# A change to a kernel

A Trainium2 kernel in Tile. Each change is traced through the code before it is run; then its result is given, and at the end why.

## The inputs

From the reference program:

~~~python
D_MODEL = 2048
BATCH = 1
SEQ = 512
DEPTH = 1
CHUNK = 64
D_MIX = D_MODEL
D_REC = D_MIX // 2
REC_BLOCKS = 8
REC_BLOCK_W = D_REC // REC_BLOCKS
CONV_W = 4
LRU_C = 8.0
D_ATT = D_MIX - D_REC
HEAD_DIM = 128
N_HEADS = D_ATT // HEAD_DIM
Q_BLOCK = 128
D_FF = -(-8 * D_MODEL // (3 * 256)) * 256
D_IN = 2 * D_REC + 3 * D_ATT + N_HEADS
EPS = 1e-6
kernel_name = "hymba_rglru_fox_adaln_block"
_drawn_inputs = setup_inputs
def setup_inputs(seed: int = 0) -> dict:
    key = jax.random.key(seed)
    ks = jax.random.split(key, 24)
    f32 = jnp.float32
    nrm = lambda k, shape, s: jax.random.normal(k, shape, f32) * s
    a0 = jax.random.uniform(ks[10], (DEPTH, D_REC), f32, 0.9, 0.999)
    return {
        'x': jax.random.normal(ks[0], (BATCH, SEQ, D_MODEL), f32),
        'c': jax.random.normal(ks[1], (BATCH, D_MODEL), f32),
        'w_ada': nrm(ks[2], (DEPTH, D_MODEL, 6 * D_MODEL), 0.5 * D_MODEL ** -0.5),
        'b_ada': nrm(ks[3], (DEPTH, 6 * D_MODEL), 0.02),
        'g_mix': 1.0 + nrm(ks[4], (DEPTH, D_MODEL), 0.02),
        'w_in': nrm(ks[5], (DEPTH, D_MODEL, D_IN), D_MODEL ** -0.5),
        'conv_w': nrm(ks[6], (DEPTH, CONV_W, D_REC), CONV_W ** -0.5),
        'conv_b': nrm(ks[7], (DEPTH, D_REC), 0.02),
        'w_gate_a': nrm(ks[8], (DEPTH, REC_BLOCKS, REC_BLOCK_W, REC_BLOCK_W), REC_BLOCK_W ** -0.5),
        'b_gate_a': nrm(ks[9], (DEPTH, D_REC), 0.02),
        'w_gate_x': nrm(ks[11], (DEPTH, REC_BLOCKS, REC_BLOCK_W, REC_BLOCK_W), REC_BLOCK_W ** -0.5),
        'b_gate_x': nrm(ks[12], (DEPTH, D_REC), 0.02),
        'lru_logit': jnp.log(a0) - jnp.log1p(-a0),
        'b_forget': 2.0 + nrm(ks[13], (DEPTH, N_HEADS), 0.5),
        'g_q': 1.0 + nrm(ks[14], (DEPTH, HEAD_DIM), 0.02),
        'g_k': 1.0 + nrm(ks[15], (DEPTH, HEAD_DIM), 0.02),
        'g_out_rec': 1.0 + nrm(ks[16], (DEPTH, D_REC), 0.02),
        'g_out_att': 1.0 + nrm(ks[17], (DEPTH, D_ATT), 0.02),
        'w_out': nrm(ks[18], (DEPTH, D_MIX, D_MODEL), D_MIX ** -0.5),
        'g_ffn': 1.0 + nrm(ks[19], (DEPTH, D_MODEL), 0.02),
        'w_up': nrm(ks[20], (DEPTH, D_MODEL, 2 * D_FF), D_MODEL ** -0.5),
        'w_down': nrm(ks[21], (DEPTH, D_FF, D_MODEL), D_FF ** -0.5),
    }
def setup_inputs(seed=0):
    import zlib
    import numpy as np
    out = dict(_drawn_inputs(seed))
    spreads = {}
    factors = {'g_mix': 8.0,
     'conv_b': 5.128,
     'b_gate_a': 25.655,
     'b_gate_x': 24.035,
     'g_q': 8.0,
     'g_k': 8.0,
     'g_out_rec': 25.243,
     'g_out_att': 24.831,
     'g_ffn': 8.0}
    for name, (base, spread) in spreads.items():
        noise = np.random.default_rng([zlib.crc32(name.encode()), seed]).standard_normal(out[name].shape)
        drawn = base * np.exp(spread * noise) if base else spread * noise
        out[name] = __import__('jax').numpy.asarray(drawn.astype(out[name].dtype))
    for name, factor in factors.items():
        out[name] = (out[name] * factor).astype(out[name].dtype)
    return out
~~~

## The kernel

This version passes the check below. Parts that the changes do not touch are left out, as marked.

~~~python
from contextlib import ExitStack
import concourse.bass as bass
import concourse.tile as tile
from concourse import mybir
from concourse.masks import make_identity
from concourse._compat import with_exitstack
F32 = mybir.dt.float32
F32R = mybir.dt.float32r
AF = mybir.ActivationFunctionType
ALU = mybir.AluOpType
AX = mybir.AxisListType
P = 128
D = 2048
S = 512
KT = D // P
NT = S // P
D_REC = 1024
NB = 8
NH = 8
DFF = 5632
FT = DFF // P
EPS = 1e-6
LRU_C = 8.0
GELU_C = 0.044715
GELU_S = 0.7978845608028654
HEAD_DIM = 128
NEG = -1.0e30
SH1, SC1, GT1, SH2, SC2, GT2 = range(6)
V_BADA, V_GMIX, V_GFFN = 0, 96, 112
V_CW, V_CB, V_BA, V_BX, V_LAM, V_GREC, V_GATT, V_GQ, V_GK = 128, 160, 168, 176, 184, 192, 200, 208, 209
NVEC = 210
AHEAD = 2000
RAW = 2
EVAC = 2500
MIX_STEPS = (12, 13, 14, 15)
FORGET_STEP = 4
MIXREC_STEPS = (1, 4)
R1STEP = (7, 9)
T_STEPS = ((10, 11, 13, 15), (0, 4, 9, 15))
YR0_AHEAD = 80
CARRY = (0, 0, 1, 1, 1, 3, 6)
WO_ADA = 5
H_ADA = (3, 4, 7, 10, 14)
HS_STEPS = (6, 7, 8, 9)
ADA_LATE = -300
SPILL_LATE = -900
PARTS = [24, 20]
HS = S // 2
NP = KT // 2
STD = 2
def R(ap):
    return ap.bitcast(F32R)
@with_exitstack
def block_kernel(ctx, tc, xT, crow, adaT, vecs, bfr, w1, wyr, wqkv0, wqkv, wgate, wout, wup0, wups, wdown, outT):
    nc = tc.nc
    PSUM = bass.MemoryType.PSUM
    cp = ctx.enter_context(tc.tile_pool(name="cp", bufs=1))
    wp = ctx.enter_context(tc.tile_pool(name="wp", bufs=3))
    ap_ = ctx.enter_context(tc.tile_pool(name="ap", bufs=2))
    pgp = ctx.enter_context(tc.tile_pool(name="pgp", bufs=1))
    sp = ctx.enter_context(tc.tile_pool(name="sp", bufs=4))
    psa = ctx.enter_context(tc.tile_pool(name="psa", bufs=4, space=PSUM))
    psm = ctx.enter_context(tc.tile_pool(name="psm", bufs=4, space=PSUM))
    drp = ctx.enter_context(tc.tile_pool(name="drp", bufs=1, space=bass.MemoryType.DRAM))
    TAGS = {"h": 32, "b": 16, "c": 16, "d": 4}
    def page(name, tag, shape=None):
        return pgp.tile(shape or [P, S], F32, tag=tag, name=name, bufs=TAGS[tag])
    def acc(name):
        return psa.tile([P, S], F32, tag="acc", name=name)
    def misc(name):
        return psm.tile([P, S], F32, tag="misc", name=name, bufs=3)
    def rgp(name):
        return psm.tile([P, S], F32, tag="rg", name=name, bufs=1)
    def small(w, name, bufs=4):
        return sp.tile([P, w], F32, tag=f"s{w}_{bufs}", name=name, bufs=bufs)
    c_b = cp.tile([P, D], F32, name="c_b")
    vec = cp.tile([P, NVEC], F32, name="vec")
    with tc.high_priority(offset=100000):
        cr = wp.tile([P, 2048], F32, tag="raw", name="cr", bufs=RAW)
        nc.sync.dma_start(out=cr[:1, 1024:2048], in_=crow[:, 1024:2048])
        nc.sync.dma_start(out=c_b[:, :1024], in_=crow[:, :1024].broadcast_to([P, 1024]))
        one = cp.tile([P, P], F32, name="ones")
        nc.vector.memset(one, 1.0)
        nc.scalar.activation(c_b[:, :1024], c_b[:, :1024], AF.Silu)
        for q in (2, 3):
            cs = slice(q * 512, (q + 1) * 512)
            pc = acc(f"cps{q}")
            nc.tensor.matmul(pc, lhsT=one[:1, :], rhs=cr[:1, cs], start=True, stop=True)
            nc.scalar.activation(c_b[:, cs], pc, AF.Silu)
        nc.sync.dma_start(out=vec, in_=vecs)
    ident = cp.tile([P, P], F32, name="ident")
    make_identity(nc, ident)
    ones = one
    mhalf = cp.tile([P, 8], F32, name="mhalf")
    nc.gpsimd.memset(mhalf, -0.5)
    dmask = cp.tile([P, P], F32, name="dmask")
# ... lines 97 to 99 left out
    ident_r = cp.tile([P, P], F32, name="ident_r")
    dmask_r = cp.tile([P, P], F32, name="dmask_r")
    nc.scalar.activation(R(ident_r), ident, AF.Copy)
    nc.scalar.activation(R(dmask_r), dmask, AF.Copy)
    triu = cp.tile([P, P], F32, name="triu")
    nc.gpsimd.affine_select(out=triu, in_=ones, pattern=[[1, P]], compare_op=ALU.is_ge,
                            fill=0.0, base=0, channel_multiplier=-1)
    bfb = cp.tile([P, NH], F32, name="bfb")
    nc.sync.dma_start(out=bfb, in_=bfr.broadcast_to([P, NH]))
    def vcol(base, i=0):
        return vec[:, base + i:base + i + 1]
    ada_acc = [cp.tile([P, 2, KT], F32, name=f"ada_acc{j}") for j in range(6)]
    mods = [cp.tile([P, KT], F32, name=f"mod{j}") for j in range(6)]
    def ada_block(j, i):
        for hf in range(2):
            t = ap_.tile([P, 1024], F32, tag="ada", name=f"ada{j}_{i}_{hf}")
            nc.sync.dma_start(out=t, in_=adaT[j * KT + i, :, hf * 1024:(hf + 1) * 1024])
            cs = c_b[:, hf * 1024:(hf + 1) * 1024]
            ac = ada_acc[j][:, hf, i:i + 1]
            nc.vector.scalar_tensor_tensor(out=t, in0=t, scalar=1.0, in1=cs, op0=ALU.mult, op1=ALU.mult, accum_out=ac)
    def ada_fast(j, i):
        for hf in range(2):
            cs = slice(hf * 1024, (hf + 1) * 1024)
            if hf:
                t = pgp.tile([P, 1024], F32, tag="qk", name=f"adf{j}_{i}", bufs=2)
            else:
                t = ap_.tile([P, 1024], F32, tag="ada", name=f"ada{j}_{i}")
            nc.sync.dma_start(out=t, in_=adaT[j * KT + i, :, cs])
            nc.vector.scalar_tensor_tensor(out=t, in0=t, scalar=1.0, in1=c_b[:, cs],
                                           op0=ALU.mult, op1=ALU.mult, accum_out=ada_acc[j][:, hf, i:i + 1])
    def ada_fin(j):
        nc.vector.tensor_add(mods[j], ada_acc[j][:, 0, :], ada_acc[j][:, 1, :])
        nc.vector.tensor_add(mods[j], mods[j], vec[:, V_BADA + j * KT:V_BADA + (j + 1) * KT])
    pending = []
    tail_lo = []
    def ada_some(n):
        with tc.high_priority(offset=ADA_LATE), tc.issue_after(tail_lo[-1]):
            for _ in range(n):
                if pending:
                    pending.pop(0)()
    def queue_ada(j, fin=None):
        for i in range(KT):
            pending.append(lambda j=j, i=i: ada_block(j, i))
        last = pending.pop()
        def tail():
            last()
            ada_fin(j)
            if fin:
                fin()
        pending.append(tail)
    def split_to(src, name, tag):
        hi, lo = page(name + "h", tag), page(name + "l", tag)
        nc.scalar.activation(R(hi), src, AF.Copy)
        nc.vector.tensor_sub(R(lo), src, hi)
        return hi, lo
    def wsplit(raw_ap, n, name):
        hi = wp.tile([P, 1024], F32, tag="whi", name=name + "h")
        lo = wp.tile([P, 1024], F32, tag="wlo", name=name + "l")
        nc.scalar.activation(R(hi[:, :n]), raw_ap, AF.Copy)
        tail_lo.append(nc.vector.tensor_sub(R(lo[:, :n]), raw_ap, hi[:, :n]).ins)
        return hi, lo
    def mm(ps, l, r, start, stop):
        nc.tensor.matmul(ps, lhsT=R(l), rhs=R(r), start=start, stop=stop)
    def stream(src, kts, width, name, raw_hook=None, ahead=AHEAD):
        for q in range(len(kts) // 4):
            with tc.high_priority(offset=ahead):
                raw = wp.tile([P, 2048], F32, tag="raw", name=f"{name}r{q}", bufs=RAW)
                nc.sync.dma_start(out=raw[:, :4 * width], in_=src[kts[q * 4] // 4])
            if raw_hook:
                raw_hook(q, raw)
            for hf in range(2):
                with tc.high_priority(offset=ahead):
                    hi, lo = wsplit(raw[:, hf * 2 * width:(hf + 1) * 2 * width], 2 * width, f"{name}{q}_{hf}")
                for k2 in range(2):
                    yield kts[q * 4 + hf * 2 + k2], hi[:, k2 * width:(k2 + 1) * width], lo[:, k2 * width:(k2 + 1) * width]
    def fm_group(src, kts, act, name, width=512, ps=None, hooks=None, **kw):
        nf = width // P
        if ps is None:
            ps = [acc(f"{name}p{f}") for f in range(nf)]
        for n, (kt, hi, lo) in enumerate(stream(src, kts, width, name, **kw)):
            ah, al = act[kt]
            for f in range(nf):
                fs = slice(f * P, (f + 1) * P)
                st, en = n == 0, n == len(kts) - 1
                mm(ps[f], hi[:, fs], ah, st, False)
                mm(ps[f], hi[:, fs], al, False, False)
                mm(ps[f], lo[:, fs], ah, False, en)
            for fn in hooks.get(n, ()) if hooks else ():
                fn()
        return ps
    def tm_group(src, act, name, width, hooks=None, **kw):
        ps = [acc(f"{name}p{t}") for t in range(NT)]
        for n, (kt, hi, lo) in enumerate(stream(src, list(range(KT)), width, name, **kw)):
            ah, al = act[kt]
            for t in range(NT):
                ts = slice(t * P, (t + 1) * P)
                st, en = n == 0, n == KT - 1
                mm(ps[t][:, :width], ah[:, ts], hi, st, False)
                mm(ps[t][:, :width], ah[:, ts], lo, False, False)
                mm(ps[t][:, :width], al[:, ts], hi, False, en)
            for fn in hooks.get(n, ()) if hooks else ():
                fn()
        return ps
    def rms_rstd(ssum, out, n, inv=None):
        nc.gpsimd.tensor_scalar(out=out, in0=ssum, scalar1=1.0 / n, scalar2=EPS, op0=ALU.mult, op1=ALU.add)
        if inv is not None:
            nc.gpsimd.tensor_copy(out=inv, in_=out)
        nc.gpsimd.tensor_tensor(out, out, mhalf[:, :out.shape[-1]], ALU.pow)
        if inv is not None:
            nc.gpsimd.tensor_mul(inv, inv, out)
    def rstd_parts(ssq, n, name, inv=None, times=None, bank=None):
        tok = small(NT, name + "t")
        bank = bank or rgp
        def sums():
            ps = bank(name + "a")
            for t in range(NT):
                nc.tensor.matmul(ps[:, t:t + 1], lhsT=ssq[:, t * P:(t + 1) * P], rhs=ones[:, 0:1], start=True, stop=True)
            nc.vector.tensor_copy(out=tok, in_=ps[:, :NT])
            rms_rstd(tok, tok, n, inv)
            if times is not None:
                nc.gpsimd.tensor_mul(tok, tok, times)
        def spread():
            pb = bank(name + "b")
            for t in range(NT):
                nc.tensor.matmul(pb[:, t * P:(t + 1) * P], lhsT=tok[:, t:t + 1].broadcast_to([P, P]), rhs=ident,
                                 start=True, stop=True)
            out = cp.tile([P, S], F32, name=name, tag="rstd_b", bufs=2)
            nc.scalar.activation(out, pb, AF.Copy)
            return out
        return sums, spread
    def rstd_bcast(*a, **kw):
        sums, spread = rstd_parts(*a, **kw)
        sums()
        return spread()
    def square_acc(ssq, src, first, name, tag):
        if first:
            nc.scalar.activation(ssq, src, AF.Square)
        else:
            sq = page(name, tag)
            nc.scalar.activation(sq, src, AF.Square)
            nc.vector.tensor_add(ssq, ssq, sq)
    def log1p_exp(dst, z, w, name):
        e = small(w, name + "e", 2)
        s = small(w, name + "s", 2)
        q = small(w, name + "q", 2)
        nc.scalar.activation(e, z, AF.Abs)
        nc.scalar.activation(e, e, AF.Exp, scale=-1.0)
        nc.vector.tensor_scalar_add(s, e, 2.0)
        nc.vector.reciprocal(s, s)
        nc.vector.tensor_mul(s, s, e)
        nc.vector.tensor_mul(q, s, s)
        nc.vector.tensor_scalar(out=dst, in0=q, scalar1=2.0 / 15.0, scalar2=2.0 / 13.0, op0=ALU.mult, op1=ALU.add)
        for k in (11, 9, 7, 5, 3, 1):
            nc.vector.tensor_mul(dst, dst, q)
            nc.vector.tensor_scalar_add(dst, dst, 2.0 / k)
        nc.vector.tensor_mul(dst, dst, s)
    ssq_x = cp.tile([P, S], F32, name="ssq_x", tag="ssq", bufs=2)
    bg = cp.tile([P, KT], F32, name="bg")
    nc.vector.tensor_scalar_add(bg, vec[:, V_BADA + SC1 * KT:V_BADA + (SC1 + 1) * KT], 1.0)
    def load_x(kt, name):
        t = ap_.tile([P, S], F32, tag="x", name=f"{name}{kt}", bufs=2)
        nc.sync.dma_start(out=t, in_=xT[kt])
        return t
    A = []
# ... lines 264 to 266 left out
    def w1_loads(kt):
        ada_fast(SC1, kt)
        xt = page(f"x{kt}", "b")
        nc.sync.dma_start(out=xt, in_=xT[kt])
        xs.append(xt)
        raws = [page(f"w1r{kt}_{i}", "d") for i in range(2)]
        for i in range(2):
            nc.sync.dma_start(out=raws[i], in_=w1[kt][:, i * 512:(i + 1) * 512])
        return xt, raws
    for kt in range(KT):
# ... lines 277 to 281 left out
        a = cp.tile([P, 1], F32, name=f"A{kt}")
        nc.vector.scalar_tensor_tensor(out=a, in0=ada_acc[SC1][:, 0, kt:kt + 1], scalar=ada_acc[SC1][:, 1, kt:kt + 1],
                                       in1=bg[:, kt:kt + 1], op0=ALU.add, op1=ALU.add)
        nc.vector.tensor_mul(a, a, vcol(V_GMIX, kt))
        A.append(a)
        h, l = page(f"hph{kt}", "h"), page(f"hpl{kt}", "h")
        nc.scalar.activation(R(h), xt, AF.Copy, scale=a)
        nc.vector.scalar_tensor_tensor(out=R(l), in0=xt, scalar=a, in1=h, op0=ALU.mult, op1=ALU.subtract)
        hp.append((h, l))
        wh = wp.tile([P, 1024], F32, tag="whi", name=f"w1h{kt}")
        wl = wp.tile([P, 1024], F32, tag="wlo", name=f"w1l{kt}")
# ... lines 293 to 297 left out
        for f in range(8):
            fs = slice(f * P, (f + 1) * P)
            mm(w1ps[f], wh[:, fs], h, kt == 0, False)
            mm(w1ps[f], wh[:, fs], l, False, False)
            mm(w1ps[f], wl[:, fs], h, False, kt == KT - 1)
    xr = [None] * 8
    for f in (4, 5, 6, 7, 0, 1, 2, 3):
        t = page(f"xr{f}", "c")
        if f % 2:
            nc.vector.tensor_copy(out=t, in_=w1ps[f])
        else:
            nc.scalar.activation(t, w1ps[f], AF.Copy)
        xd = drp.tile([P, S], F32, name=f"xrd{f}")
        with tc.high_priority(offset=SPILL_LATE):
            nc.sync.dma_start(out=xd, in_=t)
        xr[f] = xd
    rstd_x = rstd_bcast(ssq_x, D, "rstd_x", bank=acc)
    hs_ = []
    sh1 = []
    def make_h(kt):
        s1 = cp.tile([P, 1], F32, name=f"sh1_{kt}")
        nc.vector.scalar_tensor_tensor(out=s1, in0=ada_acc[SH1][:, 0, kt:kt + 1], scalar=ada_acc[SH1][:, 1, kt:kt + 1],
                                       in1=vcol(V_BADA + SH1 * KT, kt), op0=ALU.add, op1=ALU.add)
        sh1.append(s1)
        t = xs[kt]
        nc.vector.scalar_tensor_tensor(out=t, in0=t, scalar=A[kt], in1=rstd_x, op0=ALU.mult, op1=ALU.mult)
        h, l = page(f"hh{kt}", "h"), page(f"hl{kt}", "h")
        nc.scalar.activation(R(h), t, AF.Identity, bias=s1)
        nc.vector.scalar_tensor_tensor(out=R(l), in0=t, scalar=s1, in1=h, op0=ALU.add, op1=ALU.subtract)
        hs_.append((h, l))
    def sh1_block(kt):
        ada_fast(SH1, kt)
        make_h(kt)
    hk0 = {}
    for kt in range(10):
        hk0.setdefault(kt * 8 // 5, []).append(lambda kt=kt: sh1_block(kt))
    yr0 = fm_group(wyr[0], list(range(KT)), hp, "yr0", hooks=hk0, ahead=YR0_AHEAD,
                   ps=[misc(f"yr0p{f}") for f in range(3)] + [rgp("yr0p3")])
    yr = []
    for f in range(4):
        t = page(f"yr{f}", "c")
        nc.vector.tensor_mul(t, yr0[f], rstd_x)
        yd = drp.tile([P, S], F32, name=f"yrd{f}")
        with tc.high_priority(offset=SPILL_LATE):
            nc.sync.dma_start(out=yd, in_=t)
        yr.append(yd)
    queue_ada(GT1)
    queue_ada(SC2)
    queue_ada(SH2)
    queue_ada(GT2)
    def add(hooks, n, *fns):
        hooks.setdefault(n, []).extend(fns)
        return hooks
    def ada1():
        ada_some(1)
    cum = cp.tile([P, NT, NH], F32, name="cum")
    cum_d = drp.tile([NT * NH, P], F32, name="cum_d")
    y_att = [None] * NH
    ssq_att = None
    def forget(ps):
        z = cp.tile([P, NT * NH], F32, name="z")
        z3 = z.rearrange("p (t h) -> p t h", t=NT)
        for t in range(NT):
            nc.vector.tensor_add(z3[:, t, :], ps[t][:, 384:392], bfb)
        def rest():
            lf = cp.tile([P, NT * NH], F32, name="lf")
            log1p_exp(lf, z, NT * NH, "lf")
            nc.vector.scalar_tensor_tensor(out=lf, in0=z, scalar=0.0, in1=lf, op0=ALU.min, op1=ALU.subtract)
            pc = rgp("pc")
            nc.tensor.matmul(pc[:, 0:32], lhsT=triu, rhs=lf, start=True, stop=True)
            nc.tensor.matmul(pc[:, 32:64], lhsT=ones, rhs=lf, start=True, stop=True)
            tot = cp.tile([P, 2, 32], F32, name="tot")
            nc.vector.tensor_copy(out=tot.rearrange("p a b -> p (a b)"), in_=pc[:, 0:64])
            cumf = cum.rearrange("p t h -> p (t h)")
            nc.vector.tensor_copy(out=cumf[:, 0:8], in_=tot[:, 0, 0:8])
            run = tot[:, 1, 0:8]
            for t in range(1, NT):
                nc.vector.tensor_add(cumf[:, t * 8:(t + 1) * 8], tot[:, 0, t * 8:(t + 1) * 8], run)
                if t < NT - 1:
                    nc.vector.tensor_add(tot[:, 1, t * 8:(t + 1) * 8], tot[:, 1, t * 8:(t + 1) * 8], run)
                    run = tot[:, 1, t * 8:(t + 1) * 8]
            pt = rgp("pt")
            nc.tensor.transpose(out=pt[:32, :P], in_=cumf, identity=ident)
            ct = cp.tile([P, P], F32, name="ct")
            nc.vector.tensor_copy(out=ct[:32, :], in_=pt[:32, :P])
            nc.sync.dma_start(out=cum_d, in_=ct[:32, :])
        return rest
    cum_v = cum_d.rearrange("(t h) p -> h t p", h=NH)
    gqs = cp.tile([P, 1], F32, name="gqs")
    nc.vector.tensor_scalar_mul(gqs, vcol(V_GQ), HEAD_DIM ** -0.5)
    def head_evac(h, ps):
        qk = pgp.tile([P, NT, 2 * P], F32, tag="qk", name=f"qk{h}", bufs=2)
        v = page(f"v{h}", "d", [P, NT, P])
        for t in range(NT):
            if t % 2:
                nc.vector.tensor_copy(out=qk[:, t, :], in_=ps[t][:, 0:256])
            else:
                nc.scalar.activation(qk[:, t, :], ps[t][:, 0:256], AF.Copy)
            nc.scalar.activation(v[:, t, :], ps[t][:, 256:384], AF.Copy)
        return qk[:, :, 0:P], qk[:, :, P:2 * P], v
    def attention(h, q, k, v):
        st = {}
        def stats():
            ss = small(8, f"ss{h}")
            for a, z in ((0, q), (1, k)):
                sq = page(f"sq{h}_{a}", "b", [P, NT, P])
                nc.scalar.activation(sq, z, AF.Square)
                nc.vector.tensor_reduce(out=ss[:, 4 * a:4 * a + 4], in_=sq, axis=AX.X, op=ALU.add)
            rms_rstd(ss, ss, HEAD_DIM)
            for a, z in ((0, q), (1, k)):
                nc.vector.tensor_tensor(z, z, ss[:, 4 * a:4 * a + 4].unsqueeze(2).broadcast_to([P, NT, P]), ALU.mult)
        def qk_t():
            qkT = []
            for a, z, g in ((0, q, gqs), (1, k, vcol(V_GK))):
                pt = misc(f"qkt{h}_{a}")
                for t in range(NT):
                    nc.tensor.transpose(out=pt[:, t * P:(t + 1) * P], in_=z[:, t, :], identity=ident)
                zt = page(f"qkT{h}_{a}", "b")
                nc.scalar.activation(zt, pt, AF.Copy, scale=g)
                qkT.append(zt)
            st["qk"] = qkT
            cb = ap_.tile([P, NT, P], F32, tag="cb", name=f"cb{h}", bufs=1)
            nc.sync.dma_start(out=cb, in_=cum_v[h:h + 1].broadcast_to([P, NT, P]))
            cbf = cb.rearrange("p t d -> p (t d)")
            st["p"] = []
            for b in range(NT):
                n = (b + 1) * P
                bt = page(f"bt{h}_{b}", "b")
                nc.scalar.activation(bt[:, :n], cbf[:, :n], AF.Identity, scale=-1.0, bias=cum[:, b, h:h + 1])
                st["p"].append(bt)
        def score(b):
            qT, kT = st["qk"]
            n = (b + 1) * P
            bs = slice(b * P, n)
            ps = misc(f"s{h}_{b}")
            nc.tensor.matmul(ps[:, :n], lhsT=qT[:, bs], rhs=kT[:, :n], start=True, stop=False)
            mm(ps[:, bs], ident_r, dmask_r, False, True)
            p = st["p"][b]
            nm, sm = small(1, f"nm{h}_{b}"), small(1, f"sm{h}_{b}")
# ... lines 437 to 441 left out
        def pt_(kb):
            pt = misc(f"pt{h}_{kb}")
            ks = slice(kb * P, (kb + 1) * P)
            for b in range(kb, NT):
                nc.tensor.transpose(out=pt[:, b * P:(b + 1) * P], in_=st["p"][b][:, ks], identity=ident)
            qs = slice(kb * P, S)
            pT = page(f"pT{h}_{kb}", "b")
            nc.scalar.activation(pT[:, qs], pt[:, qs], AF.Copy)
            st[kb] = pT
        def pv(kb):
# ... lines 452 to 454 left out
            qs = slice(kb * P, S)
            nc.tensor.matmul(po[:, qs], lhsT=v[:, kb, :], rhs=st[kb][:, qs], start=kb == 0, stop=kb == NT - 1)
            if kb == NT - 1:
                if h == NH - 1:
                    y = pgp.tile([P, 1024], F32, tag="qk", name=f"ya{h}", bufs=2)[:, :S]
                else:
                    y = page(f"ya{h}", "b")
                nc.scalar.activation(y, po, AF.Copy)
                square_acc(ssq_att, y, h == 0, f"sqa{h}", "b")
                if h == NH - 1:
                    y_att[h] = y
                else:
                    y_att[h] = drp.tile([P, S], F32, name=f"yad{h}")
                    nc.sync.dma_start(out=y_att[h], in_=y)
        L = lambda f, *a: (lambda: f(*a))
        return [L(stats), L(qk_t), L(score, 0), L(score, 1), L(score, 2), L(score, 3),
                L(pt_, 0), L(pt_, 1), L(pv, 0), L(pt_, 2), L(pv, 1), L(pt_, 3), L(pv, 2), L(pv, 3)]
    spn = cp.tile([P, NB], F32, name="spn")
    zl = cp.tile([P, NB], F32, name="zl")
    hs = [None] * NB
    def gelu2(y, name, tag):
        w = page(name, tag)
        nc.scalar.activation(w, y, AF.Square)
        nc.vector.scalar_tensor_tensor(out=w, in0=w, scalar=1.0 / GELU_C, in1=y, op0=ALU.add, op1=ALU.mult)
        nc.scalar.activation(w, w, AF.Tanh, scale=GELU_C * GELU_S)
        nc.vector.scalar_tensor_tensor(out=w, in0=w, scalar=1.0, in1=y, op0=ALU.add, op1=ALU.mult)
        return w
    nc.vector.tensor_scalar_mul(zl, vec[:, V_LAM:V_LAM + NB], -1.0)
    def make_spn():
        log1p_exp(spn, zl, NB, "spn")
        nc.vector.scalar_tensor_tensor(out=spn, in0=zl, scalar=0.0, in1=spn, op0=ALU.max, op1=ALU.add)
        nc.vector.tensor_scalar_mul(spn, spn, -LRU_C)
    bin_ = cp.tile([P, 12], F32, name="bin")
    ba = []
    def bias_in(kt):
        if kt == 0:
            ba.extend(page(f"ba{j}", "c") for j in range(3))
        for j, sd in enumerate((w1[kt][:, :512], w1[kt][:, 512:],
                                wyr[0][kt // 4][:, (kt % 4) * 512:(kt % 4 + 1) * 512])):
            src = ap_.tile([P, S], F32, tag="x", name=f"bw{kt}_{j}", bufs=2)
            nc.sync.dma_start(out=src, in_=sd)
            s1 = sh1[kt]
            if kt == 0:
                nc.vector.tensor_scalar_mul(ba[j], src, s1)
            else:
                nc.vector.scalar_tensor_tensor(out=ba[j], in0=src, scalar=s1, in1=ba[j], op0=ALU.mult, op1=ALU.add)
    def bias_sum():
        ps = rgp("binp")
        for f in range(12):
            nc.tensor.matmul(ps[:, f:f + 1], lhsT=ba[f // 4][:, (f % 4) * P:(f % 4 + 1) * P], rhs=ones[:, 0:1],
                             start=True, stop=True)
        nc.vector.tensor_copy(out=bin_, in_=ps[:, :12])
    def rec_pair(ns):
        X, U, GP, RG, IG, last = {}, {}, {}, {}, {}, {}
        PG = []
        def conv(n):
            x = page(f"xrl{n}", "c")
            nc.sync.dma_start(out=x, in_=xr[n])
            X[n] = x
            nc.vector.tensor_mul(x, x, rstd_x)
            nc.scalar.activation(x, x, AF.Identity, bias=bin_[:, n:n + 1])
            u = page(f"u{n}", "c")
            nc.scalar.activation(u, x, AF.Identity, scale=vcol(V_CW, n * 4 + 3), bias=vcol(V_CB, n))
            for j in (1, 2, 3):
                nc.vector.scalar_tensor_tensor(out=u[:, j:], in0=x[:, :S - j], scalar=vcol(V_CW, n * 4 + 3 - j),
                                               in1=u[:, j:], op0=ALU.mult, op1=ALU.add)
            U[n] = u
            gw = page(f"gw{n}", "c", [P, 256])
            nc.sync.dma_start(out=gw, in_=wgate[n])
            GP[n] = gw
        def gate(n, a):
            ps = rgp(f"gp{n}_{a}") if len(PG) == 3 else misc(f"gp{n}_{a}")
            cs = slice(a * P, (a + 1) * P)
            nc.tensor.matmul(ps, lhsT=GP[n][:, cs], rhs=U[n], start=True, stop=True)
            PG.append(ps)
        def gates():
            for n in ns:
                for a in range(2):
                    g = page(f"g{n}_{a}", "c")
                    last["sig"] = nc.scalar.activation(g, PG.pop(0), AF.Sigmoid, bias=vcol(V_BA + a * NB, n))
                    (RG, IG)[a][n] = g
            with tc.issue_after(last["sig"].ins):
                for n in ns:
                    nc.scalar.activation(X[n], RG[n], AF.Tanh, scale=spn[:, n:n + 1])
                for n in ns:
                    last["exp"] = nc.scalar.activation(RG[n], RG[n], AF.Exp, scale=spn[:, n:n + 1])
            for n in ns:
                nc.vector.tensor_mul(IG[n], IG[n], U[n])
            for n in ns:
                nc.vector.tensor_mul(U[n], RG[n], RG[n])
                nc.vector.scalar_tensor_tensor(out=X[n], in0=U[n], scalar=1.0, in1=X[n], op0=ALU.add, op1=ALU.mult)
        def scan():
            with tc.issue_after(last["exp"].ins):
                for n in ns:
                    nc.scalar.activation(X[n], X[n], AF.Sqrt, scale=-1.0)
            for n in ns:
                nc.vector.tensor_mul(IG[n], IG[n], X[n])
            for n in ns:
                nc.vector.tensor_tensor_scan(out=U[n], data0=RG[n], data1=IG[n], initial=0.0, op0=ALU.mult, op1=ALU.add)
                hs[n] = U[n]
        def finish():
            for n in ns:
                if n < 4:
                    yl = page(f"yrl{n}", "c")
                    nc.sync.dma_start(out=yl, in_=yr[n])
                    nc.scalar.activation(yl, yl, AF.Identity, bias=bin_[:, 8 + n:9 + n])
                    rec_out(n, gelu2(yl, f"ge{n}", "c"))
                else:
                    hs[n] = drp.tile([P, S], F32, name=f"hsd{n}")
                    nc.sync.dma_start(out=hs[n], in_=U[n])
        L = lambda f, *a: (lambda: f(*a))
        n0, n1 = ns
        return [L(conv, n0), L(conv, n1), L(gate, n0, 0), L(gate, n0, 1), L(gate, n1, 0), L(gate, n1, 1), L(gates), L(scan), L(finish)]
    ssq_att = cp.tile([P, S], F32, name="ssq_att", tag="ssq", bufs=2)
    ssq_rec = cp.tile([P, S], F32, name="ssq_rec", tag="ssq", bufs=2)
    def rec_out(n, g):
        y = hs[n]
        nc.vector.scalar_tensor_tensor(out=y, in0=g, scalar=0.5, in1=y, op0=ALU.mult, op1=ALU.mult)
        square_acc(ssq_rec, y, n == 0, f"sqr{n}", "c")
        if n < 4:
            hs[n] = drp.tile([P, S], F32, name=f"yrecd{n}")
            nc.sync.dma_start(out=hs[n], in_=y)
        else:
            hs[n] = y
    ATT_STEPS = (None, 6, 8, 8, 9, 9, 12, 12, 13, 13, 14, 14, 15, 15)
    LAST_STEPS = (None, 3, 5, 5, 6, 6, 9, 9, 10, 10, 13, 13, 13, 13)
    REC_STEPS = (4, 8)
    carry = []
    hk0 = {}
    for i in range(6):
        add(hk0, i * 2, lambda i=i: sh1_block(10 + i))
    ps = tm_group(wqkv0, hs_, "h0", 392, hooks=hk0)
    frest = None
    for h in range(NH):
        with tc.high_priority(offset=EVAC):
            ev = head_evac(h, ps)
        if h == 0:
            frest = forget(ps)
            make_spn()
        att = attention(h, *ev)
        att[0]()
        hk = {}
        for n, f in zip(CARRY, carry):
            add(hk, n, f)
        carry = []
        if h == 0:
            add(hk, FORGET_STEP, frest)
        for n, f in zip((ATT_STEPS if h < NH - 1 else LAST_STEPS)[1:], att[1:]):
            add(hk, n, f)
        if h < 2:
            for kt in range(8):
                add(hk, kt * 2, lambda kt=kt + 8 * h: bias_in(kt))
        if h == 2:
            add(hk, 1, bias_sum)
        if 2 <= h < 6:
            rp = rec_pair((2 * h - 4, 2 * h - 3))
            for n, f in zip(REC_STEPS, rp):
                add(hk, n, f)
            carry = rp[len(REC_STEPS):]
        if h >= 2:
            for n in H_ADA:
                add(hk, n, ada1)
        if h < NH - 1:
            ps = tm_group(wqkv[h], hs_, f"h{h + 1}", 384, hooks=hk)
    add(hk, 8, ada1)
    att_rms = cp.tile([P, NT], F32, name="att_rms")
    mix = [None] * KT
    def reload(src, name):
        t = ap_.tile([P, S], F32, tag="x", name=name, bufs=2)
        nc.sync.dma_start(out=t, in_=src)
        return t
    def mix_att(i):
        y = reload(y_att[i], f"yal{i}") if i < NH - 1 else y_att[i]
        h, l = page(f"mx{8 + i}h", "b"), page(f"mx{8 + i}l", "b")
        g = vcol(V_GATT, i)
        nc.scalar.activation(R(h), y, AF.Copy, scale=g)
        nc.vector.scalar_tensor_tensor(out=R(l), in0=y, scalar=g, in1=h, op0=ALU.mult, op1=ALU.subtract)
        mix[8 + i] = (h, l)
    def load_hs(n):
        t = page(f"hsl{n}", "c")
        nc.sync.dma_start(out=t, in_=hs[n])
        hs[n] = t
    for i in range(4):
        add(hk, HS_STEPS[i], lambda i=i: load_hs(4 + i))
        add(hk, MIX_STEPS[i], lambda i=i: mix_att(i))
    yr1 = fm_group(wyr[1], list(range(KT)), hs_, "yr1", hooks=hk)
    for i in range(4, NH):
        mix_att(i)
    gy = []
    for f in range(4):
# ... lines 645 to 649 left out
        nc.vector.scalar_tensor_tensor(out=w, in0=w, scalar=1.0, in1=g, op0=ALU.add, op1=ALU.mult)
        gy.append(w)
    for f in range(4):
        rec_out(4 + f, gy[f])
# ... lines 654 to 656 left out
    def mix_sums():
        att_sums()
        rec_sums()
    def mix_rec():
        st_att.append(att_spread())
        ratio = rec_spread()
        for i in range(NB):
            y = reload(hs[i], f"hsr{i}") if i < 4 else hs[i]
            nc.vector.scalar_tensor_tensor(out=y, in0=y, scalar=vcol(V_GREC, i), in1=ratio, op0=ALU.mult, op1=ALU.mult)
            mix[i] = split_to(y, f"mx{i}", "h")
    def bank(i, f, name):
        return acc(name) if i % 2 == 0 else (misc(name) if f < 3 else rgp(name))
    korder = list(range(8, 16)) + list(range(8))
    a2 = cp.tile([P, KT], F32, name="a2")
    hr = []
    a2_done = []
    def with_a2():
        if not a2_done:
            while len(pending) > KT:
                ada_some(1)
            nc.vector.scalar_tensor_tensor(out=a2, in0=mods[SC2], scalar=1.0, in1=vec[:, V_GFFN:V_GFFN + KT], op0=ALU.add, op1=ALU.mult)
            a2_done.append(1)
    def make_hr(kt):
        h, l = page(f"hrh{kt}", "h"), page(f"hrl{kt}", "h")
        s = a2[:, kt:kt + 1]
        nc.scalar.activation(R(h), x1[kt], AF.Copy, scale=s)
        nc.vector.scalar_tensor_tensor(out=R(l), in0=x1[kt], scalar=s, in1=h, op0=ALU.mult, op1=ALU.subtract)
        hr.append((h, l))
    ssq_1 = cp.tile([P, S], F32, name="ssq_1", tag="ssq", bufs=2)
    x1 = [None] * KT
    late = []
    def x1_fin(t, kt):
        xt = load_x(kt, "x3_")
        nc.vector.scalar_tensor_tensor(out=t, in0=t, scalar=mods[GT1][:, kt:kt + 1], in1=xt, op0=ALU.mult, op1=ALU.add)
        square_acc(ssq_1, t, kt == 0, f"sq1_{kt}", "d")
    for g in range(4):
        hk = {}
        for n in range(WO_ADA):
            add(hk, 16 * n // WO_ADA, ada1)
        if g == 0:
            add(hk, MIXREC_STEPS[0], mix_sums)
            add(hk, MIXREC_STEPS[1], mix_rec)
        for n, fn in zip((5, 7, 9, 11), late):
            add(hk, n, fn)
        late = []
        ps = fm_group(wout[g], korder, mix, f"wo{g}", hooks=hk, ps=[bank(g, f, f"wo{g}p{f}") for f in range(4)])
        for f in range(4):
            kt = g * 4 + f
            t = page(f"x1_{kt}", "c")
            gt = mods[GT1][:, kt:kt + 1]
            if g < 3:
                nc.vector.tensor_mul(t, ps[f], st_att[0])
            else:
                xt = load_x(kt, "x3_")
                nc.vector.scalar_tensor_tensor(out=t, in0=ps[f], scalar=gt, in1=st_att[0], op0=ALU.mult, op1=ALU.mult)
                nc.vector.tensor_add(t, t, xt)
            x1[kt] = t
            if g < 3:
                late.append(lambda t=t, kt=kt: x1_fin(t, kt))
            else:
                square_acc(ssq_1, t, kt == 0, f"sq1_{kt}", "d")
            if g == 3:
                with_a2()
            if g == 3 and f == 0:
                for k2 in range(12):
                    make_hr(k2)
            if g == 3:
                make_hr(kt)
    r1 = []
    x1d = [None] * KT
    T = {p: [None] * NP for p in range(1, 8)}
    b11 = []
    t_tags = ["b"] * 14 + ["h"] * 28 + ["h"] * 4 + ["b"] * 2 + ["c"] * 8
    def make_h2(kt):
        t = ap_.tile([P, S], F32, tag="x", name=f"h2x{kt}", bufs=2)
        nc.vector.scalar_tensor_tensor(out=t, in0=x1[kt], scalar=a2[:, kt:kt + 1], in1=r1[0], op0=ALU.mult, op1=ALU.mult)
        nc.scalar.activation(t, t, AF.Identity, bias=mods[SH2][:, kt:kt + 1])
        x1d[kt] = drp.tile([P, S], F32, name=f"x1d{kt}")
        nc.sync.dma_start(out=x1d[kt], in_=x1[kt])
        return t
    def t_split(src, name):
        hi, lo = page(name + "h", t_tags.pop(0)), page(name + "l", t_tags.pop(0))
        nc.scalar.activation(R(hi), src, AF.Copy)
        nc.vector.tensor_sub(R(lo), src, hi)
        return hi, lo
# ... lines 742 to 755 left out
        for (pa, pb), src, nm in (((2, 3), t2, "tc"), ((5, 6), ta, "td"), ((7, 4), tb, "te")):
# ... lines 757 to 759 left out
    def up_bias(q, raw, acc_):
        for k in range(4):
            kt = q * 4 + k
            src = raw[:, k * 512:(k + 1) * 512]
            s2 = mods[SH2][:, kt:kt + 1]
            if kt == 0:
                nc.vector.tensor_scalar_mul(acc_, src, s2)
            else:
                nc.vector.scalar_tensor_tensor(out=acc_, in0=src, scalar=s2, in1=acc_, op0=ALU.mult, op1=ALU.add)
    actd = []
    def spill_act(src, f):
        hi, lo = page(f"ach{f}", "c"), page(f"acl{f}", "c")
        nc.scalar.activation(R(hi), src, AF.Copy)
        nc.vector.tensor_sub(R(lo), src, hi)
        d = drp.tile([2, P, S], F32, name=f"actd{f}")
        nc.sync.dma_start(out=d[0], in_=hi)
        nc.sync.dma_start(out=d[1], in_=lo)
        actd.append(d)
    def up_out(gi, ps, bup, fs):
        for f in fs:
            t, t2 = page(f"sg{gi}_{f}", "d"), page(f"su{gi}_{f}", "d")
            nc.vector.tensor_mul(t, ps[f], r1[0])
            nc.scalar.activation(t, t, AF.Silu, bias=bup[:, f:f + 1])
            nc.vector.tensor_mul(t2, ps[2 + f], r1[0])
            nc.vector.scalar_tensor_tensor(out=t, in0=t2, scalar=bup[:, 2 + f:3 + f], in1=t, op0=ALU.add, op1=ALU.mult)
            spill_act(t, 2 * gi + f)
    def up_fin(gi, ps, bu_acc):
        bup = cp.tile([P, 4], F32, name=f"bup{gi}")
        pb = acc(f"bup_p{gi}") if gi % 2 else misc(f"bup_p{gi}")
        for f in range(4):
            nc.tensor.matmul(pb[:, f:f + 1], lhsT=bu_acc[:, f * P:(f + 1) * P], rhs=ones[:, 0:1], start=True, stop=True)
        with tc.high_priority(offset=600):
            nc.vector.tensor_copy(out=bup, in_=pb[:, :4])
        return lambda: up_out(gi, ps, bup, range(2))
    for gi in range(STD):
        hk = {}
# ... lines 796 to 801 left out
        bu_acc = cp.tile([P, S], F32, name=f"bu_acc{gi}", tag="rstd_b", bufs=2)
        ps = fm_group(wup0[gi], list(range(KT)), hr, f"up{gi}", hooks=hk, raw_hook=lambda q, raw: up_bias(q, raw, bu_acc),
                      ps=[bank(gi, f, f"up{gi}p{f}") for f in range(4)])
# ... lines 805 to 807 left out
    def fast_chunk(f, c):
        nm = f"uq{f}_{c}"
        with tc.high_priority(offset=AHEAD):
            if c:
                ra = pgp.tile([P, 1024], F32, tag="qk", name=nm + "ra", bufs=2)
                rb = ap_.tile([P, 1024], F32, tag="ada", name=nm + "rb")
            else:
                raw = wp.tile([P, 2048], F32, tag="raw", name=nm + "r", bufs=RAW)
# ... lines 816 to 838 left out
    for f in range(2 * STD, FT):
        ps = [bank(f, b, f"uf{f}p{b}") for b in range(4)]
# ... lines 841 to 853 left out
        w1_, w2_ = (ap_.tile([P, S], F32, tag="x", name=f"uw{f}_{i}", bufs=2) for i in range(2))
# ... lines 855 to 868 left out
    for pi, part in enumerate(PARTS):
# ... lines 870 to 875 left out
        last = pi == len(PARTS) - 1
        for g in range(4):
# ... lines 878 to 894 left out
            for f in range(4):
# ... lines 896 to 902 left out
                if not last:
                    t = page(f"dnt{kt}", "d")
                    nc.scalar.activation(t, ps[f], AF.Copy)
                    dn_a[kt] = drp.tile([P, S], F32, name=f"dna{kt}")
# ... lines 907 to 917 left out
def _pieces(w):
    import numpy as np
    k, n = w.shape
    return np.ascontiguousarray(w.reshape(k // 512, 4, 128, n).transpose(0, 2, 1, 3)).reshape(k // 512, 128, 4 * n)
def _quads(w):
    import numpy as np
    q = w.reshape(2, 4, 2, 128, 2, 44, 128)[..., 2 * STD:, :].transpose(5, 0, 3, 4, 2, 1, 6)
    g = [q[:, :, :, 0, 0], q[:, :, :, 0, 1], q[:, :, :, 1, 1], q[:, :, :, 1, 0]]
    return np.ascontiguousarray(np.stack(g, axis=3)).reshape(44 - 2 * STD, 2, 128, 2048)
def kernel(**inputs):
# ... lines 928 to 958 left out
    for name, a in arrays.items():
        a = np.ascontiguousarray(a)
        ins["in_" + name] = a
        args.append(nc.dram_tensor("in_" + name, a.shape, mybir.dt.from_np(a.dtype), kind="ExternalInput").ap())
    args.append(nc.dram_tensor("out_T", (16, 128, 512), F32, kind="ExternalOutput").ap())
# ... lines 964 to 969 left out
~~~

## The check

Each version is built for the chip and then run in the instruction-level simulator with its race detector on. The run must end, and the outputs must be finite and agree with the reference within bounds. A version can fail by a data race, a semaphore race, a deadlock, NaN or inf, wrong values, a read of memory that it has not written, or a refusal by the build. The simulator fills memory that was never written with NaN and refuses most reads of bytes that still belong to an earlier tile. Tile gives a tile its slot at its first write; tiles of one tag take their slots in the order in which the code first writes them, while other ready work may be reordered; a deadlock over slots is found when the kernel is built.

## Change 1, to the kernel above

~~~diff
--- before.py
+++ after.py
@@ -38,7 +38,7 @@
 R1STEP = (7, 9)
 T_STEPS = ((10, 11, 13, 15), (0, 4, 9, 15))
 YR0_AHEAD = 80
-CARRY = (0, 0, 1, 1, 1, 3, 6)
+CARRY = (4, 4, 5, 5, 5, 7, 7, 10)
 WO_ADA = 5
 H_ADA = (3, 4, 7, 10, 14)
 HS_STEPS = (6, 7, 8, 9)
@@ -110,10 +110,18 @@
         return vec[:, base + i:base + i + 1]
     ada_acc = [cp.tile([P, 2, KT], F32, name=f"ada_acc{j}") for j in range(6)]
     mods = [cp.tile([P, KT], F32, name=f"mod{j}") for j in range(6)]
+    ada_ready = {}
+    def ada_load(j, i):
+        ts = [ap_.tile([P, 1024], F32, tag="ada", name=f"ada{j}_{i}_{hf}") for hf in range(2)]
+        for hf in range(2):
+            nc.sync.dma_start(out=ts[hf], in_=adaT[j * KT + i, :, hf * 1024:(hf + 1) * 1024])
+        ada_ready[j, i] = ts
     def ada_block(j, i):
+        if (j, i) not in ada_ready:
+            ada_load(j, i)
+        ts = ada_ready.pop((j, i))
         for hf in range(2):
-            t = ap_.tile([P, 1024], F32, tag="ada", name=f"ada{j}_{i}_{hf}")
-            nc.sync.dma_start(out=t, in_=adaT[j * KT + i, :, hf * 1024:(hf + 1) * 1024])
+            t = ts[hf]
             cs = c_b[:, hf * 1024:(hf + 1) * 1024]
             ac = ada_acc[j][:, hf, i:i + 1]
             nc.vector.scalar_tensor_tensor(out=t, in0=t, scalar=1.0, in1=cs, op0=ALU.mult, op1=ALU.mult, accum_out=ac)
@@ -132,21 +140,23 @@
         nc.vector.tensor_add(mods[j], mods[j], vec[:, V_BADA + j * KT:V_BADA + (j + 1) * KT])
     pending = []
     tail_lo = []
-    def ada_some(n):
+    def ada_some(n, ahead=True):
         with tc.high_priority(offset=ADA_LATE), tc.issue_after(tail_lo[-1]):
             for _ in range(n):
                 if pending:
-                    pending.pop(0)()
+                    pending.pop(0)[1]()
+                    if ahead and pending and pending[0][0][0] != GT2:
+                        ada_load(*pending[0][0])
     def queue_ada(j, fin=None):
         for i in range(KT):
-            pending.append(lambda j=j, i=i: ada_block(j, i))
-        last = pending.pop()
+            pending.append(((j, i), lambda j=j, i=i: ada_block(j, i)))
+        at, last = pending.pop()
         def tail():
             last()
             ada_fin(j)
             if fin:
                 fin()
-        pending.append(tail)
+        pending.append((at, tail))
     def split_to(src, name, tag):
         hi, lo = page(name + "h", tag), page(name + "l", tag)
         nc.scalar.activation(R(hi), src, AF.Copy)
@@ -357,8 +367,10 @@
     def forget(ps):
         z = cp.tile([P, NT * NH], F32, name="z")
         z3 = z.rearrange("p (t h) -> p t h", t=NT)
-        for t in range(NT):
-            nc.vector.tensor_add(z3[:, t, :], ps[t][:, 384:392], bfb)
+        with tc.high_priority(offset=EVAC):
+            for t in range(NT):
+                nc.vector.tensor_add(z3[:, t, :], ps[t][:, 384:392], bfb)
+        tot = cp.tile([P, 2, 32], F32, name="tot")
         def rest():
             lf = cp.tile([P, NT * NH], F32, name="lf")
             log1p_exp(lf, z, NT * NH, "lf")
@@ -366,7 +378,6 @@
             pc = rgp("pc")
             nc.tensor.matmul(pc[:, 0:32], lhsT=triu, rhs=lf, start=True, stop=True)
             nc.tensor.matmul(pc[:, 32:64], lhsT=ones, rhs=lf, start=True, stop=True)
-            tot = cp.tile([P, 2, 32], F32, name="tot")
             nc.vector.tensor_copy(out=tot.rearrange("p a b -> p (a b)"), in_=pc[:, 0:64])
             cumf = cum.rearrange("p t h -> p (t h)")
             nc.vector.tensor_copy(out=cumf[:, 0:8], in_=tot[:, 0, 0:8])
@@ -376,12 +387,14 @@
                 if t < NT - 1:
                     nc.vector.tensor_add(tot[:, 1, t * 8:(t + 1) * 8], tot[:, 1, t * 8:(t + 1) * 8], run)
                     run = tot[:, 1, t * 8:(t + 1) * 8]
+        def rest2():
+            cumf = cum.rearrange("p t h -> p (t h)")
             pt = rgp("pt")
             nc.tensor.transpose(out=pt[:32, :P], in_=cumf, identity=ident)
             ct = cp.tile([P, P], F32, name="ct")
             nc.vector.tensor_copy(out=ct[:32, :], in_=pt[:32, :P])
             nc.sync.dma_start(out=cum_d, in_=ct[:32, :])
-        return rest
+        return rest, rest2
     cum_v = cum_d.rearrange("(t h) p -> h t p", h=NH)
     gqs = cp.tile([P, 1], F32, name="gqs")
     nc.vector.tensor_scalar_mul(gqs, vcol(V_GQ), HEAD_DIM ** -0.5)
@@ -486,18 +499,25 @@
         nc.vector.tensor_scalar_mul(spn, spn, -LRU_C)
     bin_ = cp.tile([P, 12], F32, name="bin")
     ba = []
+    bias_src = {}
+    def bias_load(n):
+        kt, j = divmod(n, 3)
+        if kt < KT:
+            sd = (w1[kt][:, :512], w1[kt][:, 512:], wyr[0][kt // 4][:, (kt % 4) * 512:(kt % 4 + 1) * 512])[j]
+            bias_src[n] = ap_.tile([P, S], F32, tag="x", name=f"bw{kt}_{j}", bufs=2)
+            nc.sync.dma_start(out=bias_src[n], in_=sd)
     def bias_in(kt):
         if kt == 0:
             ba.extend(page(f"ba{j}", "c") for j in range(3))
-        for j, sd in enumerate((w1[kt][:, :512], w1[kt][:, 512:],
-                                wyr[0][kt // 4][:, (kt % 4) * 512:(kt % 4 + 1) * 512])):
-            src = ap_.tile([P, S], F32, tag="x", name=f"bw{kt}_{j}", bufs=2)
-            nc.sync.dma_start(out=src, in_=sd)
-            s1 = sh1[kt]
+            bias_load(0)
+            bias_load(1)
+        for j in range(3):
+            src, s1 = bias_src.pop(3 * kt + j), sh1[kt]
             if kt == 0:
                 nc.vector.tensor_scalar_mul(ba[j], src, s1)
             else:
                 nc.vector.scalar_tensor_tensor(out=ba[j], in0=src, scalar=s1, in1=ba[j], op0=ALU.mult, op1=ALU.add)
+            bias_load(3 * kt + j + 2)
     def bias_sum():
         ps = rgp("binp")
         for f in range(12):
@@ -507,10 +527,13 @@
     def rec_pair(ns):
         X, U, GP, RG, IG, last = {}, {}, {}, {}, {}, {}
         PG = []
+        def fetch(n):
+            X[n] = page(f"xrl{n}", "c")
+            nc.sync.dma_start(out=X[n], in_=xr[n])
+            GP[n] = page(f"gw{n}", "c", [P, 256])
+            nc.sync.dma_start(out=GP[n], in_=wgate[n])
         def conv(n):
-            x = page(f"xrl{n}", "c")
-            nc.sync.dma_start(out=x, in_=xr[n])
-            X[n] = x
+            x = X[n]
             nc.vector.tensor_mul(x, x, rstd_x)
             nc.scalar.activation(x, x, AF.Identity, bias=bin_[:, n:n + 1])
             u = page(f"u{n}", "c")
@@ -519,9 +542,6 @@
                 nc.vector.scalar_tensor_tensor(out=u[:, j:], in0=x[:, :S - j], scalar=vcol(V_CW, n * 4 + 3 - j),
                                                in1=u[:, j:], op0=ALU.mult, op1=ALU.add)
             U[n] = u
-            gw = page(f"gw{n}", "c", [P, 256])
-            nc.sync.dma_start(out=gw, in_=wgate[n])
-            GP[n] = gw
         def gate(n, a):
             ps = rgp(f"gp{n}_{a}") if len(PG) == 3 else misc(f"gp{n}_{a}")
             cs = slice(a * P, (a + 1) * P)
@@ -552,11 +572,16 @@
             for n in ns:
                 nc.vector.tensor_tensor_scan(out=U[n], data0=RG[n], data1=IG[n], initial=0.0, op0=ALU.mult, op1=ALU.add)
                 hs[n] = U[n]
+        YL = {}
+        def fetch_y():
+            for n in ns:
+                if n < 4:
+                    YL[n] = page(f"yrl{n}", "c")
+                    nc.sync.dma_start(out=YL[n], in_=yr[n])
         def finish():
             for n in ns:
                 if n < 4:
-                    yl = page(f"yrl{n}", "c")
-                    nc.sync.dma_start(out=yl, in_=yr[n])
+                    yl = YL[n]
                     nc.scalar.activation(yl, yl, AF.Identity, bias=bin_[:, 8 + n:9 + n])
                     rec_out(n, gelu2(yl, f"ge{n}", "c"))
                 else:
@@ -564,7 +589,7 @@
                     nc.sync.dma_start(out=hs[n], in_=U[n])
         L = lambda f, *a: (lambda: f(*a))
         n0, n1 = ns
-        return [L(conv, n0), L(conv, n1), L(gate, n0, 0), L(gate, n0, 1), L(gate, n1, 0), L(gate, n1, 1), L(gates), L(scan), L(finish)]
+        return [L(fetch, n0), L(fetch, n1), L(conv, n0), L(conv, n1), L(gate, n0, 0), L(gate, n0, 1), L(gate, n1, 0), L(gate, n1, 1), L(gates), L(scan), L(fetch_y), L(finish)]
     ssq_att = cp.tile([P, S], F32, name="ssq_att", tag="ssq", bufs=2)
     ssq_rec = cp.tile([P, S], F32, name="ssq_rec", tag="ssq", bufs=2)
     def rec_out(n, g):
@@ -576,9 +601,11 @@
             nc.sync.dma_start(out=hs[n], in_=y)
         else:
             hs[n] = y
-    ATT_STEPS = (None, 6, 8, 8, 9, 9, 12, 12, 13, 13, 14, 14, 15, 15)
-    LAST_STEPS = (None, 3, 5, 5, 6, 6, 9, 9, 10, 10, 13, 13, 13, 13)
-    REC_STEPS = (4, 8)
+    ATT_STEPS = (None, 6, 8, 9, 10, 11, 14, 14, 15)
+    TAIL_STEPS = (0, 0, 1, 1, 2)
+    LAST_STEPS = (None, 4, 5, 6, 7, 8, 10, 10, 11, 11, 12, 12, 13, 14)
+    tail = []
+    REC_STEPS = (0, 3, 5, 9)
     carry = []
     hk0 = {}
     for i in range(6):
@@ -594,13 +621,18 @@
         att = attention(h, *ev)
         att[0]()
         hk = {}
+        for n, f in zip(TAIL_STEPS, tail):
+            add(hk, n, f)
         for n, f in zip(CARRY, carry):
             add(hk, n, f)
         carry = []
         if h == 0:
-            add(hk, FORGET_STEP, frest)
-        for n, f in zip((ATT_STEPS if h < NH - 1 else LAST_STEPS)[1:], att[1:]):
+            add(hk, FORGET_STEP, frest[0])
+            add(hk, FORGET_STEP + 2, frest[1])
+        steps = ATT_STEPS if h < NH - 1 else LAST_STEPS
+        for n, f in zip(steps[1:], att[1:]):
             add(hk, n, f)
+        tail = att[len(steps):]
         if h < 2:
             for kt in range(8):
                 add(hk, kt * 2, lambda kt=kt + 8 * h: bias_in(kt))
@@ -673,7 +705,7 @@
     def with_a2():
         if not a2_done:
             while len(pending) > KT:
-                ada_some(1)
+                ada_some(1, False)
             nc.vector.scalar_tensor_tensor(out=a2, in0=mods[SC2], scalar=1.0, in1=vec[:, V_GFFN:V_GFFN + KT], op0=ALU.add, op1=ALU.mult)
             a2_done.append(1)
     def make_hr(kt):
~~~

### Trace

1. Hunks in order.
 - `CARRY` becomes eight steps.
 - `ada_load`/`ada_ready` split the adaLN loads from their use (tag `ada`, 2 slots of `[P, 1024]`).
 - `ada_some` gets `ahead`, and `pending` holds `((j, i), fn)` pairs.
 - `forget` raises the priority of the four `z3` adds, moves `tot`'s declaration, and splits `rest` into `rest`/`rest2` (tag `rg`, `cum_d`).
 - `bias_load` loads two sources ahead (tag `x`, 2 slots).
 - `rec_pair` gains `fetch` and `fetch_y` (tag `c`, 16 slots) and returns 12 items.
 - `ATT_STEPS` is cut to 9 entries, `TAIL_STEPS` moves the last five attention parts into the next group, and `LAST_STEPS` and `REC_STEPS` change.
 - The head loop adds `tail` and both forget parts; `with_a2` passes `ahead=False`.

2. `ada` slots, first trip. `ada_some(1)` pops `(GT1, 0)`. `ada_ready` is empty, so `ada_load` DMAs both halves into two slots, then two `scalar_tensor_tensor` run. Next `ada_load(GT1, 1)` writes two new tiles, each needing a slot released by one of those vector instructions, which precede it in code. On the next call `(GT1, 1)` is in `ada_ready` and is popped, so every tile read was DMAed under its own key. The only traced instructions on `tail_lo[-1]`'s engine are the vector ones, so the DMAs get no new edge.

3. Does a preloaded pair stay in both slots while another user of tag `ada` waits? The queue is GT1, SC2, SH2, GT2, 16 each. Calls are 5 for each of h = 2..7 (30), one at `add(hk, 8, ada1)`, and 5 x 4 in the output projection: 51. Call 47 preloads `(SH2, 15)` and call 48 consumes it; then `pending[0][0][0] != GT2` is false, so nothing is preloaded. `ada_fast` ended with `sh1_block(15)` in group h0, before the first `ada_some`, and `fast_chunk`'s `rb` comes after call 51. At `with_a2` 13 entries remain, so its loop makes no trip. The two slots are empty of stranded preloads when `fast_chunk` starts.

4. Tails of the queue. `at, last = pending.pop()` unpacks the pair; the replacement keeps the key `(j, 15)`, so the preload key and the key `ada_block` uses agree. `ada_fin(j)` still follows the sixteenth block, so all 16 columns of `ada_acc[j]` are written first. `.pop(0)[1]()` is the only printed consumer.

5. `x` slots. `bias_in(0)` loads n = 0 and 1. At kt 0, j 0 it reads 0 then loads 2, whose slot is released by the read of 0 just traced; j 1 reads 1, loads 3; j 2 reads 2, loads 4. A middle trip, kt 7: reads 21, 22, 23 and loads 23, 24, 25; the next head's first call is kt 8 and reads 24. The last, kt 15: reads 45, 46, 47, loads 47, and 48 and 49 give kt = 16, blocked by `if kt < KT`. No preload is stranded, and the other printed users of tag `x` (`reload`, `load_x`, `make_h2`, and `w1_`/`w2_`) come from h = 7 on. `divmod` gives the same three sources in the same j order.

6. Forget gate. `frest[0]` goes to step 4 and `frest[1]` to step 6, and both are added before the attention hooks. Could `qk_t` at step 6 read `cum_d` before it is written? At step 6 the list has `rest2`, then `qk_t`, so the DMA into `cum_d` is traced before the read through `cum_v` and Tile orders it. `cum` itself is complete in `rest`. `tot` is first written inside `rest` at the `tensor_copy` as before; `z` is written before `rest` reads it, and the priority only moves the reads of `ps` earlier. `pc` is read out before `pt` takes the one `rg` slot.

7. Lengths of the schedules. `rec_pair` returns fetch, fetch, conv, conv, four gates, `gates`, `scan`, `fetch_y`, `finish`. `REC_STEPS` takes 4, at 0, 3, 5, 9; the carry has 8 and `CARRY` has 8, so nothing is dropped by `zip`. Attention has 14 parts: `ATT_STEPS` covers indexes 0 to 8 and `att[9:]` is 5, which matches `TAIL_STEPS`; `LAST_STEPS` has 14 and leaves no tail. The h = 5 pair's carry is used at h = 6, and the h = 6 tail at h = 7 in the `yr1` group, so all parts run.

8. Order of the moved parts. Head h runs `pt_0`, `pt_1` at 14, `pv(0)` at 15, then in the next group `pt_2`, `pv(1)` at 0, `pt_3`, `pv(2)` at 1, `pv(3)` at 2. `start` and `stop` stay in order, and each `pv(kb)` follows its `pt_(kb)`. `h`, `v` and `st` are bound per call of `attention`. `bin_` is written at step 1 of h = 2 and first read by `conv` at step 5. `fetch` writes `X[n]` and `GP[n]` before `conv` and `gate`; `YL` is filled at step 7 before `finish` at 10.

9. Tag `c`, 16 slots. In the h = 2 group: `ba` 3 plus the first fetch 2, `ba` released at step 1, then 6 for the pair after both convs. With h = 3: at step 3 it is 6 + 4 = 10; at step 5 `gates` adds four `g` while the first pair's two `gw` end at the gate matmuls: 8 + 4 = 12, then `u` of the new pair 13. At step 7 `scan` releases X, RG, IG, leaving 2 + 5, and `fetch_y` adds 2. At step 10: 6 + 4, plus `gelu2`'s page and `sqr`: 12. Even with slow spills the pages' releases precede the later needs in code.

10. Tags `b`, `d` and `qk`. The next head's two `sq` pages are traced with `bt2`, `bt3` and pT1 of the old head still live, and `x` pages ended in group h0: far below 16. `v{h}` and `v{h+1}` overlap, 2 of 4 in `d`. `qk{h}` is last read in `qk_t`, so its two slots rotate as needed. At h = 7, `mix_att` takes 2 pages of `b` at 12 to 15 while `bt3`, pT2 and pT3 drain; the 16 mix pages complete only after `pv(3)` at 14 in code.

11. PSUM `misc`. Gates at 4 and 5 take three `misc` and the fourth takes `rg`. With no attention tile between them for h = 3..6 (`qk_t` is at 6, the tail ends at 2), the three are free once the tail's PSUM tiles have been copied out, and `gates` at 5 releases them. The h = 7 group has no carry.

12. The `po` allocation is among the left-out lines of `pv`. Suppose it holds the single `rg` bank from step 15 to step 2: `bias_sum` at step 1 of h = 2 then asks for `rgp("binp")` between `pv(2)` and `pv(3)` of head 1. Is that a cycle? `binp` waits for `po`'s read after `pv(3)`. `pv(3)` needs pT3, `v` and `po`, all traced before `bias_sum` and none dependent on `binp`; its `y` and `sqa` pages are in `b`, which `bias_sum` does not use. Other ready work may pass the blocked matmuls, so `pv(3)` and the copy run and the bank frees. The carry's `rg` gate at step 5 comes after both, and `pc`/`pt` belong to group h1 at 4 and 6, where no `po` is open. If `po` is a `misc` tile, one of three is held with `pt_` tiles passing one at a time, and `rg` is not involved.

13. PSUM flags and legality. Each `po` and `binp` is a whole bank of its own, so the zero region that the Trainium skill's PSUM page describes for `first_mm` does not reach another group's partial sum. The DMAs added go SBUF to and from DRAM on the sync queue, and no GpSimd instruction is moved onto PSUM. No new SBUF bytes are allocated.

14. Weighing. No unordered access, unwritten read or changed arithmetic was found. The riskiest new access is `rgp("binp")` while head 1's output may still hold `rg`, closed by `pv(3)` having no dependence on `bias_sum`; the residue is the unseen `po` line. The forecast is that the version will pass, with a deadlock over `rg` as the remaining possibility.

Verdict before the run: it passes the check (chance of passing: 80 in 100).

### Result

The version passed the check. It also gave the right result on a Trainium2 chip.

## Why change 1 passed

A near version deadlocked:

~~~text
DeadlockException: Deadlock detected!
Tile uq6_1ra_8096 (needed by I-8099, InstDMACopy from kernel.py::850) is waiting for a slot of tag 'qk' of pool 'pgp' (bufs=2); all of that tag's slots are held by uq4_1ra_7616, uq5_1ra_7856.
Tile uq4_1rb_7617 (needed by I-7618, InstDMACopy from kernel.py::849) is waiting for a slot of tag 'ada' of pool 'ap' (bufs=2); all of that tag's slots are held by ada5_3_0_6528, ada5_3_1_6529.
[cut]
~~~

From that version to this one:

~~~diff
--- before.py
+++ after.py
@@ -146,5 +146,5 @@
                 if pending:
                     pending.pop(0)[1]()
-                    if ahead and pending:
+                    if ahead and pending and pending[0][0][0] != GT2:
                         ada_load(*pending[0][0])
     def queue_ada(j, fin=None):
~~~

The change loads most of the queued adaLN blocks one call before their use, and a preloaded pair fills both slots of tag `ada`. That is safe if the consuming call comes before the next user of the tag. The risky point is the last of the printed calls. GT1, SC2 and SH2 make 48 blocks; the printed calls number 30 + 1 + 20 = 51.

Without the new condition, call 51 consumes `(GT2, 2)` and preloads `(GT2, 3)`. Since `GT2` is 5, that is exactly the message's pair, `ada5_3_0_6528` and `ada5_3_1_6529`, holding both slots. `uq4_1rb_7617`, the `rb` of the first streamed column, then waits for a slot; `uq4_1ra_7616` and `uq5_1ra_7856` hold `qk`, so `uq6_1ra_8096` waits too. The consumer of the stranded pair lies in left-out lines and the message is cut, so the closing edge is likely, not shown.

The line `pending[0][0][0] != GT2` stops preloading from call 48 on (call 47 makes the last preload), so every GT2 block loads at its use. In the kernel before the change, `ada_block` loaded and consumed together, so no pair outlived its call. The message shows both slots still held by the preloaded pair, which fits the rule that a slot is held until the tile's last access, read or write, has finished.

The trace in hindsight. Step 3 decided it: it counted 51 calls, found that call 48 ends preloading, and concluded "The two slots are empty of stranded preloads when `fast_chunk` starts". The message's `ada5_3` agrees with the 51. Step 14 named `rgp("binp")` as the riskiest access; the near version broke at step 3's place instead. Step 12 rested on a left-out line, the allocation of `po`; the pass settles that no slot cycle arose there, though not which tag `po` uses. Step 3 also could not see where the remaining 13 blocks are consumed; the pass settles that they find slots.

To carry over. When a load is moved one call ahead of its use, count the calls to the last one and check that no preloaded tile still holds its tag's slots when another user of that tag begins.
